# A change to a kernel

A Trainium2 kernel in raw Bass. Each change is traced through the code before it is run; then its result is given, and at the end why.

## The inputs

From the reference program:

~~~python
D_MODEL = 1024
BATCH = 1
SEQ = 512
DEPTH = 1
N_META = 16
D_CONV_GRP = D_MODEL
CONV_WIDTH = 3
CONV_HEADS = 8
SSD_HEADS = 16
SSD_HEAD_DIM = 64
D_SSD = SSD_HEADS * SSD_HEAD_DIM
SSD_GROUPS = 4
D_STATE = 128
SSD_CONV = 4
CHUNK = 128
D_MIX = D_CONV_GRP + D_SSD
SSD_XBC = D_SSD + 2 * SSD_GROUPS * D_STATE
D_IN_PROJ = 3 * D_CONV_GRP + D_SSD + SSD_XBC + SSD_HEADS
N_EXPERTS = 32
TOP_K = 4
D_FF = D_MODEL
SWIGLU_ALPHA = 1.702
SWIGLU_LIMIT = 7.0
MOE_BLOCK = 128
EPS = 1e-5
kernel_name = "hymba_conv_ssd_moe_layer"
_drawn_inputs = setup_inputs
def setup_inputs(seed: int = 0) -> dict:
    key = jax.random.key(seed)
    ks = jax.random.split(key, 24)
    f32 = jnp.float32
    nrm = lambda k, shp, s: jax.random.normal(k, shp, f32) * s
    dt = jnp.exp(jax.random.uniform(ks[9], (DEPTH, SSD_HEADS), f32)
                 * (jnp.log(0.1) - jnp.log(0.001)) + jnp.log(0.001))
    return {
        "x": nrm(ks[0], (BATCH, SEQ, D_MODEL), 1.0),
        "meta_tokens": nrm(ks[1], (N_META, D_MODEL), 1.0),
        "norm_mix_w": 1.0 + nrm(ks[2], (DEPTH, D_MODEL), 0.02),
        "w_in": nrm(ks[3], (DEPTH, D_MODEL, D_IN_PROJ), D_MODEL ** -0.5),
        "conv_short_w": nrm(ks[4], (DEPTH, CONV_WIDTH, D_CONV_GRP), CONV_WIDTH ** -0.5),
        "conv_norm_w": 1.0 + nrm(ks[5], (DEPTH, D_CONV_GRP), 0.02),
        "ssd_conv_w": nrm(ks[6], (DEPTH, SSD_CONV, SSD_XBC), SSD_CONV ** -0.5),
        "ssd_conv_b": nrm(ks[7], (DEPTH, SSD_XBC), 0.01),
        "ssd_dt_bias": dt + jnp.log(-jnp.expm1(-dt)),
        "ssd_a_log": jnp.log(jax.random.uniform(ks[8], (DEPTH, SSD_HEADS), f32, 1.0, 16.0)),
        "ssd_d": 1.0 + nrm(ks[10], (DEPTH, SSD_HEADS), 0.1),
        "ssd_norm_w": 1.0 + nrm(ks[11], (DEPTH, D_SSD), 0.02),
        "w_out": nrm(ks[12], (DEPTH, D_MIX, D_MODEL), D_MIX ** -0.5),
        "norm_ffn_w": 1.0 + nrm(ks[13], (DEPTH, D_MODEL), 0.02),
        "router_w": nrm(ks[14], (DEPTH, D_MODEL, N_EXPERTS), D_MODEL ** -0.5),
        "router_b": nrm(ks[15], (DEPTH, N_EXPERTS), 0.01),
        "w_gate_up": nrm(ks[16], (DEPTH, N_EXPERTS, D_MODEL, 2 * D_FF), D_MODEL ** -0.5),
        "b_gate_up": nrm(ks[17], (DEPTH, N_EXPERTS, 2 * D_FF), 0.01),
        "w_down": nrm(ks[18], (DEPTH, N_EXPERTS, D_FF, D_MODEL), D_FF ** -0.5),
        "b_down": nrm(ks[19], (DEPTH, N_EXPERTS, D_MODEL), 0.01),
        "norm_final_w": 1.0 + nrm(ks[20], (D_MODEL,), 0.02),
    }
def setup_inputs(seed=0):
    import zlib
    import numpy as np
    out = dict(_drawn_inputs(seed))
    spreads = {}
    factors = {'b_gate_up': 8.0, 'b_down': 8.0, 'norm_final_w': 2.946}
    for name, (base, spread) in spreads.items():
        noise = np.random.default_rng([zlib.crc32(name.encode()), seed]).standard_normal(out[name].shape)
        drawn = base * np.exp(spread * noise) if base else spread * noise
        out[name] = __import__('jax').numpy.asarray(drawn.astype(out[name].dtype))
    for name, factor in factors.items():
        out[name] = (out[name] * factor).astype(out[name].dtype)
    return out
~~~

## The kernel

This version passes the check below. Parts that the changes do not touch are left out, as marked.

~~~python
from contextlib import ExitStack
import numpy as np
import concourse.bass as bass
from concourse import mybir
F32 = mybir.dt.float32
F32R = mybir.dt.float32r
BF16 = mybir.dt.bfloat16
I32 = mybir.dt.int32
U32 = mybir.dt.uint32
ALU = mybir.AluOpType
ACT = mybir.ActivationFunctionType
AX_X = mybir.AxisListType.X
ds = bass.ds
P = 128
D = 1024
KC = D // P
META = 16
SEQ = 512
LEN = META + SEQ
TT = SEQ // P
# ... lines 21 to 23 left out
XBC_TILES = 16
EXPERTS, TOPK = 32, 4
EPS = 1e-5
ALPHA, LIMIT = 1.702, 7.0
BLOCK = 96
# ... lines 29 to 35 left out
LANES, LANE = 4, 32
GRANULES = BLOCK // LANE
QUARTER = D // LANES
FF_LANE = D // LANES
FF_BLOCKS = FF_LANE // LANE
SLOTS = 6
HALF = LEN // 2
CHALF = (SEQ + 4) // 2
# ... lines 44 to 51 stand in the diff
class Steps:
    def __init__(self, eng, sem):
        self.eng, self.sem, self.before, self.n = eng, sem, 0, 0
    def done(self, ins):
        ins.then_inc(self.sem, 1)
        self.n += 1
    def settled(self):
        self.eng.wait_ge(self.sem, self.before + self.n)
    def enter(self, i, per):
        self.start, self.per = self.before + self.n, per
        self.before, self.n = i * per + self.start, 0
    def leave(self, times):
        assert self.n == self.per, (self.n, self.per)
        self.before, self.n = self.start + self.per * times, 0
def build(nc, xT_d, xrow_d, par_d, wdt_d, win_d, wout_d, rows_d, rw_d, rb_d, moe_d, bgu_d, bd_d, out_d):
    ctx = ExitStack()
    with ctx:
        def sem(name):
            return ctx.enter_context(nc.semaphore(name))
# ... lines 71 to 76 left out
        yk_d = nc.dram_tensor("expert_rows", [TOPK * SEQ, D], F32).ap()
# ... lines 78 to 83 left out
        late_a = sb("reg_a", [P, XBC_TILES * LEN])
# ... lines 85 to 107 left out
        def view(region, at, *shape):
            n = int(np.prod(shape))
            v = region[:, at:at + n]
            if len(shape) == 2:
                v = v.rearrange("p (a b) -> p a b", a=shape[0])
            if len(shape) == 3:
                v = v.rearrange("p (a b c) -> p a b c", a=shape[0], b=shape[1])
            return v
# ... lines 116 to 142 left out
        h2 = view(late_a, 0, TT, D)
        w_ffn, w_fin = view(reg_k, 0, D), view(reg_k, D, D)
        x_res = view(reg_x, 0, 2, D)
        n2b = view(reg_b, 0, 2, D)
        n2T = view(reg_v, 0, KC, P)
# ... lines 148 to 160 stand in the diff
            return view(ring_r, WOUT_SLOT[r] * PIECE, PIECE)
        def y_hi(t):
# ... lines 163 to 165 left out
        def y_lo(t):
            return view(vcs_r, (2 + t) * SEQ, SEQ)
# ... lines 168 to 175 stand in the diff
        flag = view(late_a, 4928, EXPERTS, BLOCKS_MAX - 1)
        cum = view(late_a, 5120, EXPERTS * (BLOCKS_MAX - 1))
        hit = view(late_a, 5312, EXPERTS * (BLOCKS_MAX - 1))
        hit2 = view(late_a, 5504, EXPERTS * (BLOCKS_MAX - 1))
        gm = view(late_a, 5696, TT, EXPERTS)
        xg = view(moe_f, 5120, GRANULES, QUARTER)
        y_sb = view(moe_f, 1024, GRANULES, QUARTER)
        xT = view(moe_f, 1792, KC, BLOCK)
        glu, up, sig = (view(moe_f, 2560 + n * FF_BLOCKS * BLOCK, FF_BLOCKS, BLOCK) for n in range(3))
# ... lines 185 to 190 stand in the diff
        def yk(m, hf):
            return slot(GU - DN + 2 * m + hf).rearrange("p (k d) -> p k d", k=2)
        y_last = view(moe_f, 6656, D)
        last_gate = view(late_a, 6336, TT, P)
# ... lines 195 to 197 left out
        o_sb = [view(r, n * D, D) for r in (reg_b, reg_x) for n in range(2)]
        par = sb("par", [P, PAR_W])
        wdt = view(reg_x, 0, KC * LANE)
# ... lines 201 to 203 left out
        ident = sb("ident", [P, P])
# ... lines 205 to 220 left out
        gates = sb("gates", [P, TT * TOPK])
        small = sb("small", [P, 8])
        cnt = sb("cnt", [P, EXPERTS])
# ... lines 224 to 230 left out
        idx_next = sb("idx_next", [P, GRANULES * 2], I32)
        idx_kept = [sb(f"idx_kept{n}", [P, GRANULES * 2], I32) for n in range(2)]
# ... lines 233 to 238 stand in the diff
        extra_in = [sem("extra_in0"), sem("extra_in1"), sem("extra_in2")]
# ... lines 240 to 261 left out
        x_res_in, out_done, h2_ready, h2_ss, n2_ready, n2_out = (
            [sem("x_res_in0"), sem("x_res_in1")], sem("out_done"), sem("h2_ready"), sem("h2_ss"), sem("n2_ready"),
# ... lines 264 to 266 left out
            sem("out_hi_ready"), sem("out_lo_ready"), sem("y_hi_ready"), sem("y_lo_ready"))
# ... lines 268 to 274 stand in the diff
            sem("rank_done"), sem("pos_ready"), sem("table_out"), sem("list_ready"), sem("list_out"), sem("list_in"))
# ... lines 276 to 284 left out
        yk_in, o_sum, o_ms, o_ready, out_out = (
            [[sem(f"yk_in{n}_{hf}") for n in range(TT)] for hf in range(2)], sem("o_sum"), sem("o_ms"), sem("o_ready"), sem("out_out"))
# ... lines 287 to 306 left out
        def col(name, at, n=1):
            return par[:, ds(PAR[name] + at, n)]
# ... lines 309 to 312 left out
        def _(sp):
            for n in range(4):
                sp.dma_start(nT[:, 2 * n:2 * n + 2, :], xT_d[:, 2 * n:2 * n + 2, :]).then_inc(xT_in[n], 16)
                if n == 0:
                    sp.dma_start(par[:, :], par_d).then_inc(par_in, 16)
            sp.dma_start(slot(0)[:, 0:KC * 256], win_d[0]).then_inc(w_in[0], 16)
            sp.dma_start(slot(1)[:, 0:KC * 256], win_d[1]).then_inc(w_in[1], 16)
            sp.dma_start(wdt, wdt_d).then_inc(par_in, 16)
# ... lines 321 to 325 left out
            with sp.Fori(1, A_ITER) as i:
                for s in range(2):
                    hold(wl_ready, i * A_TILES - 1 + s)
                    sp.dma_start(slot(s)[:, 0:KC * 256], win_d[ds(2 * i + s, 1)]).then_inc(w_in[s], 16)
            def second(i, waits):
                for s in range(3):
# ... lines 332 to 335 left out
                    sp.dma_start(slot(s)[:, 0:KC * 256], win_d[ds(8 + 3 * i + s, 1)]).then_inc(w_in[s], 16)
# ... lines 337 to 348 left out
            for s in range(4):
                if s < 3:
                    sp.wait_ge(wl_ready, WT_B + B_TILES * (TT - 1) + 4 + s)
                sp.dma_start(slot(s)[:, 0:KC * 256], win_d[8 + 3 * TT + s]).then_inc(w_in[s], 16)
            sp.wait_ge(y_done, TT)
            def wout(r, s):
                sp.dma_start(slot(s)[:, 0:2 * D], wout_d[r]).then_inc(w_in[s], 16)
# ... lines 356 to 370 left out
            for q in range(2):
                sp.dma_start(slot(q), moe_d[0, q]).then_inc(w_in[q], 16)
            for m in range(TT):
                if m == TT - 1:
                    for n in range(4):
                        sp.wait_ge(wout_used, 5 + n)
                        for q in (2 + n, SLOTS + n):
                            sp.dma_start(slot(q), moe_d[0, q]).then_inc(w_in[q], 16)
                    for q in range(SLOTS + 4, PIECES):
                        sp.dma_start(slot(q), moe_d[0, q]).then_inc(w_in[q], 16)
                    sp.dma_start(bias, bgu_d).then_inc(bias_in, 16)
                    sp.dma_start(y_last[BLOCK:P, :], bd_d).then_inc(bd_in, 16)
# ... lines 383 to 385 left out
                sp.wait_ge(n2_ready, m + 1)
                sp.dma_start(n2_d[m * P:(m + 1) * P, :], n2b[:, m % 2, :]).then_inc(n2_out[m % 2], 16)
# ... lines 388 to 399 left out
            def gate_up(j, e, first=0):
                for q in range(first, GU):
                    hold(gu_used, j * GU + (q + 1 - GU))
                    sp.dma_start(slot(q), piece_of(e, q)).then_inc(w_in[q], 16)
# ... lines 404 to 430 left out
            for m in range(TT):
                rows = yk_d.rearrange("(t k) d -> t k d", k=TOPK)[m * P:(m + 1) * P]
                for hf in range(2):
                    sp.dma_start(yk(m, hf), rows[:, 2 * hf:2 * hf + 2, :]).then_inc(yk_in[hf][m], 16)
            for m in range(TT - 1):
                sp.wait_ge(o_ready, m + 1)
                sp.dma_start(out_d[m * P:(m + 1) * P, :], o_sb[m]).then_inc(out_out, 16)
            for hf in range(2):
                c = slice(hf * 512, (hf + 1) * 512)
                sp.wait_ge(o_ready, TT + hf)
                sp.dma_start(out_d[(TT - 1) * P:, c], o_sb[TT - 1][:, c]).then_inc(out_out, 16)
            sp.wait_ge(out_out, 16 * (TT + 1))
        @block.gpsimd
        def _(pool):
# ... lines 445 to 468 left out
            g.iota(v3[:, :, :, 0], pattern=[[P * LANES, TT], [0, TOPK]], base=0, channel_multiplier=LANES).then_inc(consts, 1)
            g.iota(v3[:, :, :, 1], pattern=[[P * TOPK * LANES, TT], [LANES, TOPK]], base=0, channel_multiplier=TOPK * LANES).then_inc(consts, 1)
# ... lines 471 to 505 left out
            pool.wait_ge(table_out, 16 * TT * TOPK)
# ... lines 507 to 510 left out
            def list_rows(base):
                for l in range(LANES):
                    pool.dma_start(idx_raw[l * LANE:(l + 1) * LANE, :],
                                   table_d[ds(base, BLOCK), :].rearrange("(r g) t -> r (g t)", g=GRANULES)).then_inc(idx_in, 16)
            def lane_rows():
                return g.tensor_tensor(idx_next[:, :], idx_raw[:, :], lane_off[:, :], ALU.add)
            def gather():
                for n in range(GRANULES):
                    g.indirect_dma_start(out=xg[:, n, :], out_offset=None, in_=n2_parts,
                                         in_offset=bass.IndirectOffsetOnAxis(
                                             ap=idx_next[:, 2 * n:2 * n + 1].bitcast(U32), axis=0),
                                         bounds_check=SEQ * LANES - 1, oob_is_err=False).then_inc(x_in, 16)
            def scatter():
                for n in range(GRANULES):
                    g.indirect_dma_start(out=yk_parts, in_=y_sb[:, n, :], in_offset=None,
                                         out_offset=bass.IndirectOffsetOnAxis(
                                             ap=idx_now[:, 2 * n + 1:2 * n + 2].bitcast(U32), axis=0),
                                         bounds_check=TOPK * SEQ * LANES - 1, oob_is_err=False).then_inc(y_out, 16)
            def move_rows(to, of):
                g.tensor_copy(to[:, :], of[:, :]).then_inc(idx_moved, 1)
            mid1, mid2 = idx_kept
            list_rows(2 * CAPACITY)
            pool.wait_ge(lane_ready, LANES)
            pool.wait_ge(idx_in, 16 * LANES)
# ... lines 535 to 539 left out
            pool.wait_ge(idx_in, 2 * 16 * LANES)
            g.tensor_tensor(idx_now[:, :], idx_raw[:, :], lane_off[:, :], ALU.add).then_inc(idx_moved, 1)
            pool.wait_ge(idx_moved, 3)
            list_rows(CAPACITY)
            pool.wait_ge(idx_in, 3 * 16 * LANES)
            g.tensor_tensor(mid1[:, :], idx_raw[:, :], lane_off[:, :], ALU.add).then_inc(idx_moved, 1)
# ... lines 546 to 549 left out
            pool.wait_ge(x_in, 16 * GRANULES)
            pool.wait_ge(idx_in, 4 * 16 * LANES)
            lane_rows().then_inc(idx_moved, 1)
            pool.wait_ge(idx_moved, 5)
            pool.sem_inc(y_room, 1)
            pool.wait_ge(first_done, 2)
            for q in range(GRANULES):
                g.iota(tok_iota[q * LANE:(q + 1) * LANE, :], pattern=[[LANES, SEQ]], base=q, channel_multiplier=0,
                       allow_small_or_imprecise_dtypes=True).then_inc(slot_iota_ready, 1)
            pool.wait_ge(slot_iota_ready, 2 + GRANULES)
# ... lines 560 to 578 left out
        def _(act):
# ... lines 580 to 591 left out
            def split(n, done, s, t, here=None):
                if here is not None:
                    act.wait_ge(w_in[s], here)
                if done is not None:
                    act.wait_ge(tile_done, done)
                a.copy(w_hi[:, n % 2, :], slot(s)[:, t * KC * P:(t + 1) * KC * P]).then_inc(wh_ready, 1)
            split(0, None, 0, 0, 16)
            split(1, None, 1, 0, 16)
            for c in range(KC):
                act.wait_ge(norm_ready, c + 1)
                a.copy(n_hi[:, c, :], nT[:, c, :]).then_inc(nh_ready, 1)
# ... lines 603 to 638 left out
            a.copy(b_tok[0:META, :, :].rearrange("p g n -> p (g n)"), bank[0:META, 6, :]).then_inc(meta_b, 1)
            with act.Fori(0, TT) as i:
# ... lines 641 to 656 left out
                a.copy(b_tok.rearrange("p g n -> p (g n)"), bank[:, 6, :]).then_inc(b_ready, 1)
# ... lines 658 to 677 left out
            def out_high(r):
                act.wait_ge(w_in[WOUT_SLOT[r]], 16 * WOUT_USE[r])
# ... lines 680 to 682 left out
                a.copy(out_hi(r), slot(WOUT_SLOT[r])).then_inc(out_hi_ready, 1)
            def y_high(t):
# ... lines 685 to 691 left out
                a.copy(y_hi(t), y_tile(t)).then_inc(y_hi_ready, 1)
# ... lines 693 to 732 left out
            def root(m, between=None):
                act.wait_ge(h2_ready, m + 1)
                a.activation(junk, h2[:, m, :], ACT.Square, accum_out=small[:, m:m + 1]).then_inc(h2_ss, 1)
# ... lines 736 to 738 left out
                a.activation(small[:, m:m + 1], small[:, m:m + 1], ACT.Sqrt).then_inc(rs_root, 1)
# ... lines 740 to 745 left out
            def route(m, turned=False):
# ... lines 747 to 750 left out
                a.copy(lane_sums, bank[:, 2 * m, 0:P]).then_inc(part_ready, 1)
                act.wait_ge(top_ready, m + 1)
                a.activation(gates[:, m * TOPK:(m + 1) * TOPK], top[:, 0:TOPK], ACT.Exp, bias=small[:, 4:5],
                             accum_out=small[:, 5:6]).then_inc(gate_e, 1)
            for m in range(TT - 1):
                root(m)
                route(m)
# ... lines 758 to 769 stand in the diff
            def sigmoid(j):
                act.wait_ge(glu_ready, j + 1)
                a.activation(sig, glu, ACT.Sigmoid, scale=ALPHA).then_inc(sig_ready, 1)
            def evict(j):
# ... lines 774 to 776 left out
                a.copy(y_sb.rearrange("p g x -> p (g x)"), y[:, 0:GRANULES * QUARTER]).then_inc(y_ready, 1)
# ... lines 778 to 788 left out
            a.activation(small[:, 7:8], ones[:, 0:1], ACT.Sqrt).then_inc(rs_root, 1)
            for m in range(TT):
                act.wait_ge(o_sum, m + 1)
                a.activation(junk, o_sb[m], ACT.Square, accum_out=small[:, m:m + 1]).then_inc(h2_ss, 1)
                act.wait_ge(o_ms, m + 1)
                a.activation(small[:, m:m + 1], small[:, m:m + 1], ACT.Sqrt).then_inc(rs_root, 1)
        @block.vector
        def _(dve):
# ... lines 797 to 799 left out
            def rooted(base=None):
                roots[0] += 1
                dve.wait_ge(rs_root, roots[0] if base is None else base)
# ... lines 803 to 841 left out
            steps.done(v.tensor_scalar(dt_raw_t, bank[:, 4, 0:P + META], col("dt_bias", 0), None, ALU.add))
# ... lines 843 to 852 left out
            for lo, hi in ((0, P), (P, P + META)):
                v.tensor_tensor_scan(acs_t[:, lo:hi], ones[:, 0:hi - lo], da_t[:, lo:hi], 0.0,
                                     ALU.mult, ALU.add).then_inc(acs_ready, 1)
# ... lines 856 to 866 left out
            v.tensor_copy(dtk[0:META, 3 * P:], bank[0:META, 7, 3 * P:3 * (P + LANE)]).then_inc(dtk_ready, 1)
# ... lines 868 to 870 left out
            v.tensor_tensor(xw[0:META, :, :], bank[0:META, 4:6, :].rearrange("p a (h d) -> p (a h) d", d=HD),
                            dtk[0:META, 3 * P + LANE:3 * P + LANE + HEADS].unsqueeze(2).to_broadcast([META, HEADS, HD]), ALU.mult).then_inc(meta_x, 1)
# ... lines 873 to 904 left out
            def chunk_step(i, third=True):
# ... lines 906 to 965 left out
                    ins = v.scalar_tensor_tensor(y_ssd[:, t, ds(i * P, P)], chunk[:, t, :], col("ssd_d", t),
                                                 bank[:, 4 + t // 4, (t % 4) * P:(t % 4 + 1) * P], ALU.mult, ALU.add)
# ... lines 968 to 971 left out
                v.tensor_tensor(state.rearrange("p h d -> p (h d)"), state.rearrange("p h d -> p (h d)"),
                                bank[:, 6:8, :].rearrange("p a b -> p (a b)"), ALU.add).then_inc(state_ready, 1)
# ... lines 974 to 1002 left out
                    v.scalar_tensor_tensor(y_ssd[:, 2 * g + t, :], y_ssd[:, 2 * g + t, :], col("ssd_norm", 2 * g + t),
                                           sq[:, 0, 0:SEQ], ALU.mult, ALU.mult).then_inc(ys_ready, 1)
# ... lines 1005 to 1038 left out
            v.tensor_tensor(r3, r3, col("norm_ffn", 0, KC).unsqueeze(2).to_broadcast([P, KC, EXPERTS]), ALU.mult
                            ).then_inc(rw_ready, 1)
# ... lines 1041 to 1047 left out
            ins.then_inc(stack_ready, 1)
# ... lines 1049 to 1052 left out
            def residual(m):
# ... lines 1054 to 1058 left out
                v.tensor_tensor(h2[:, m, :], x_res[:, m % 2, :], bank[:, 2 * m:2 * m + 2, :].rearrange("p a b -> p (a b)"),
                                ALU.add).then_inc(h2_ready, 1)
            def root_mean(m):
                dve.wait_ge(h2_ss, m + 1)
                v.tensor_scalar(small[:, m:m + 1], small[:, m:m + 1], 1.0 / D, EPS, ALU.mult, ALU.add).then_inc(rs_raw, 1)
                rooted()
                steps.done(v.reciprocal(small[:, m:m + 1], small[:, m:m + 1]))
                steps.settled()
            def scaled(m):
# ... lines 1068 to 1075 stand in the diff
                steps.done(v.scalar_tensor_tensor(logit, bank[:, 2 * m + 1, 0:EXPERTS], small[:, m:m + 1], rb[:, :],
                                                  ALU.mult, ALU.add))
# ... lines 1078 to 1087 left out
                v.tensor_scalar(small[:, 4:5], top[:, 0:1], -1.0, None, ALU.mult).then_inc(top_ready, 1)
                dve.wait_ge(hot_ready, (m + 1) * TOPK)
# ... lines 1090 to 1096 left out
            def gated(m):
# ... lines 1098 to 1100 left out
                gm = gates[:, m * TOPK:(m + 1) * TOPK]
                steps.done(v.tensor_scalar(gm, gm, small[:, 6:7], None, ALU.mult))
            def place(m):
# ... lines 1104 to 1112 stand in the diff
                steps.settled()
                pm = pos_f[:, m * TOPK:(m + 1) * TOPK]
                steps.done(v.tensor_reduce(pm, picked, AX_X, ALU.add))
                steps.settled()
                v.tensor_copy(pos_i[:, m * TOPK:(m + 1) * TOPK], pm).then_inc(pos_ready, 1)
# ... lines 1118 to 1127 left out
                    v.tensor_copy(n2T.rearrange("p c t -> p (c t)")[:, 512:], bank[:, 2 * TT - 1, :]).then_inc(h2_in_rest, 1)
                place(m)
# ... lines 1130 to 1154 stand in the diff
            steps.done(ins)
            steps.settled()
# ... lines 1157 to 1186 left out
            dve.sem_inc(gm_ready, 1)
            def x_transposed(n):
# ... lines 1189 to 1195 stand in the diff
            v.tensor_scalar(up_bias, up_bias, 1.0, None, ALU.add).then_inc(bias_ready, 1)
            dve.wait_ge(bias_ready, 1)
            def activations(j, e, follows=True, at=0, last=False):
                def bias_col(k, b):
                    return bias[:, ds(e * (2 * FF_BLOCKS) + (k * FF_BLOCKS + b), 1)]
                gate, lin = (bank[:, at:at + GRANULES, k * FF_LANE:(k + 1) * FF_LANE].rearrange("p g (b r) -> p g b r", r=LANE)
                             for k in range(2))
                dve.wait_ge(gu_used, j * GU + GU)
                dve.wait_ge(act_ready, j + 1)
                v.transpose(glu.rearrange("p b (g r) -> p g b r", g=GRANULES), gate).then_inc(gate_raw, 1)
                v.transpose(up.rearrange("p b (g r) -> p g b r", g=GRANULES), lin).then_inc(gu_free, 1)
                dve.wait_ge(gate_raw, j + 1)
                for b in range(FF_BLOCKS):
                    ins = v.tensor_scalar(glu[:, b, :], glu[:, b, :], bias_col(0, b), LIMIT, ALU.add, ALU.min)
                ins.then_inc(glu_ready, 1)
                if follows:
                    x_transposed(j + 2)
                dve.wait_ge(gu_free, j + 2)
                for b in range(FF_BLOCKS):
                    ins = v.tensor_scalar(up[:, b, :], up[:, b, :], bias_col(1, b), 1.0 - LIMIT, ALU.add, ALU.max)
                ins.then_inc(up_ready, 1)
                dve.wait_ge(up_ready, j + 1)
                dve.wait_ge(glu_ready, j + 1)
                v.scalar_tensor_tensor(up, up, 1.0 + LIMIT, glu, ALU.min, ALU.mult).then_inc(lin_ready, 1)
                dve.wait_ge(lin_ready, j + 1)
                dve.wait_ge(sig_ready, j + 1)
# ... lines 1222 to 1228 stand in the diff
            steps.settled()
            for m in range(TT):
# ... lines 1231 to 1237 stand in the diff
            activations(ahead, last, last=True)
            roots[0] += 1
# ... lines 1240 to 1251 left out
            v.scalar_tensor_tensor(last_of[0:BLOCK, :], tok_iota[0:BLOCK, :], pos_f[0:BLOCK, 0:1], bank[0:BLOCK, 7, :],
                                   ALU.is_equal, ALU.mult).then_inc(diag_ready, 1)
            dve.wait_ge(dn_used, n_blocks * DN + 2 * DN)
            for l in range(2, LANES):
                for n in range(GRANULES):
                    ins = v.tensor_copy(y_last[n * LANE:(n + 1) * LANE, l * QUARTER:(l + 1) * QUARTER], y_of(l, n))
# ... lines 1258 to 1269 stand in the diff
                v.tensor_tensor(o_sb[m], o_sb[m], bank[:, b:b + 2, :].rearrange("p a b -> p (a b)"), ALU.add
                                ).then_inc(o_sum, 1)
# ... lines 1272 to 1280 left out
            for m in range(TT):
                if m + 1 < TT:
                    rows(m + 1)
                dve.wait_ge(h2_ss, TT + m + 1)
                v.tensor_scalar(small[:, m:m + 1], small[:, m:m + 1], 1.0 / D, EPS, ALU.mult, ALU.add).then_inc(o_ms, 1)
# ... lines 1286 to 1289 left out
        def _(pe):
            mm = nc.tensor.matmul
# ... lines 1292 to 1414 left out
            def head_squares(i, t):
                pe.wait_ge(sq_ready, i * 2 + (1 + t))
                pe.wait_ge(free[t], i * 4 + FREE0 + 3)
                mm(pair(t, 0, SEQ), ones[:, :], sqb[:, t, 0:SEQ], start=True, stop=True).then_inc(tile_done, 1)
# ... lines 1419 to 1492 left out
            def logits(m):
                pe.wait_ge(part_ready, m + 1)
                pe.wait_ge(stack_ready, 1)
                mm(bank[:, 2 * m + 1, 0:EXPERTS], lane_sums, stack, start=True, stop=True).then_inc(logit_done, 1)
            def rank(m):
                pe.wait_ge(hot_ready, (m + 1) * TOPK)
                for n in range(m):
                    pe.wait_ge(mb_ready, n + 1)
                    mm(bank[:, 2 * m + 1, EXPERTS:2 * EXPERTS], ones_bf[:, :], m_bf[:, n * EXPERTS:(n + 1) * EXPERTS],
                       start=n == 0, stop=False)
                for k in range(TOPK):
                    ins = mm(bank[:, 2 * m + 1, EXPERTS:2 * EXPERTS], lt_bf[:, :], onehot[:, m * TOPK + k, :],
# ... lines 1505 to 1530 stand in the diff
            ins.then_inc(out_done, 1)
            for m in range(1, TT):
                if m > 1:
                    rank(m - 2)
                for r in range(4, 8):
# ... lines 1536 to 1539 left out
                        ins.then_inc(out_done, 1)
                    if r == 4:
# ... lines 1542 to 1571 stand in the diff
                    opens = first and g * width % 512 == 0
                    for l in range(LANES):
                        ins = mm(out[l * LANE:(l + 1) * LANE, g * width:(g + 1) * width],
                                 x[:, at, g * LANE:(g + 1) * LANE], w[:, l * width:(l + 1) * width],
                                 start=opens, stop=last, skip_group_check=True)
                return ins
            def piece_here(j, q, skipped=0):
                pe.wait_ge(w_in[q], j * 16 + 16 * (HELD[q] + 1 - skipped))
            def gate_up(j, apart=False, skipped=1, x=xT, between=None, at=0):
                pe.wait_ge(xT_ready, j + 1)
                if at == 0:
                    pe.wait_ge(gu_free, j + 1)
                for q in range(GU):
                    if apart and q < 3:
                        pe.wait_ge(extra_in[q], 16)
# ... lines 1587 to 1593 stand in the diff
                pe.wait_ge(y_ready, j + 1)
                for q in range(GU, PIECES):
# ... lines 1596 to 1599 left out
                        piece_here(j, s)
                    for u in range(2):
# ... lines 1602 to 1618 stand in the diff
            n_blocks = pe.value_load(blocks[0:1, 2 * LIST + 4:2 * LIST + 5], min_val=EXPERTS, max_val=LIST - 1)
            pe.wait_ge(diag_ready, TT)
            pe.wait_ge(gu_free, 3)
            for m in range(TT):
                ins = mm(bank[0:BLOCK, 7, m * P:(m + 1) * P], ones[:, 0:BLOCK], last_gate[:, m, :], start=m == 0, stop=m == TT - 1,
                         skip_group_check=True)
# ... lines 1625 to 1646 left out
def kernel(**inputs):
    import concourse.bacc as bacc
    from concourse.bass_utils import run_bass_kernel_spmd
    a = {k: np.asarray(x) for k, x in inputs.items()}
    def chunks(w):
        return w.reshape(-1, P, w.shape[-1]).transpose(1, 0, 2)
    def tiled(w):
# ... lines 1654 to 1659 stand in the diff
    par[:, PAR["norm_mix"]:][:, :8] = columns(a["norm_mix_w"][0])
    par[:, PAR["conv_short"]:][:, :24] = a["conv_short_w"][0].reshape(3, KC, P).transpose(2, 1, 0).reshape(P, 24)
    par[:, PAR["conv_norm"]:][:, :8] = columns(a["conv_norm_w"][0])
    par[:, PAR["ssd_conv"]:][:, :64] = a["ssd_conv_w"][0].reshape(4, XBC_TILES, P).transpose(2, 1, 0).reshape(P, 64)
# ... lines 1664 to 1671 stand in the diff
    w_in = a["w_in"][0]
    c_b, c_c, c_x, z, xbc = 0, D, 2 * D, 3 * D, 4 * D
# ... lines 1674 to 1676 left out
    pairs += [(z + P * m, z + P * n) for m, n in ((0, 2), (1, 3), (4, 5), (6, 7))]
    win = np.stack([tiled(np.concatenate([w_in[:, m:m + P], w_in[:, n:n + P]], axis=1)) for m, n in pairs])
# ... lines 1679 to 1685 stand in the diff
    moe[:, :GU].reshape(EXPERTS, KC, LANES, LANE, LANES, 2, FF_LANE)[...] = wgu.transpose(0, 2, 1, 3, 5, 4, 6)
    wdn = a["w_down"][0].reshape(EXPERTS, LANES, FF_BLOCKS // 2, 2, LANE, D)
# ... lines 1688 to 1695 stand in the diff
    arrays = {f"in_{k}": np.ascontiguousarray(x) for k, x in arrays.items()}
    nc = bacc.Bacc("TRN2", target_bir_lowering=False, num_devices=1)
    args = [nc.dram_tensor(k, x.shape, mybir.dt.from_np(x.dtype), kind="ExternalInput").ap() for k, x in arrays.items()]
    out = nc.dram_tensor("out_0", (SEQ, D), F32, kind="ExternalOutput").ap()
# ... lines 1700 to 1702 left out
~~~

## The check

Each version is built for the chip and then run in the instruction-level simulator with its race detector on. The run must end, and the outputs must be finite and agree with the reference within bounds. A version can fail by a data race, a semaphore race, a deadlock, NaN or inf, wrong values, a read of memory that it has not written, or a refusal by the build. The simulator fills memory that was never written with NaN and refuses most reads of bytes that still belong to an earlier tile.

## Change 1, to the kernel above

~~~diff
--- before.py
+++ after.py
@@ -44,8 +44,7 @@
 PAR = {}
 _n = 0
 for _name, _w in (("norm_mix", 8), ("conv_short", 24), ("conv_norm", 8), ("ssd_conv", 64), ("ssd_bias", 16),
-                  ("ssd_d", 8), ("ssd_norm", 8), ("dt_bias", 1), ("a_log", 1), ("norm_ffn", 8),
-                  ("norm_lanes", 8)):
+                  ("ssd_d", 8), ("ssd_norm", 8), ("dt_bias", 1), ("a_log", 1), ("norm_ffn", 8)):
     PAR[_name] = _n
     _n += _w
 PAR_W = _n
@@ -148,13 +147,11 @@
         junk = view(late_a, 5824, D)
         onehot = view(late_a, 4096, TT * TOPK * EXPERTS // 2).bitcast(BF16).rearrange("p (a b) -> p a b", a=TT * TOPK)
         slot_iota = view(late_a, 8192, BLOCK)
-        chosen = view(late_a, 7456, TT, BLOCK)
+        chosen = view(late_a, 6848, TT, 2, BLOCK)
         lane_sums = view(late_a, 7840, P)
         stack = view(late_a, 8288, EXPERTS)
         slot_iota1 = view(late_a, 8320, BLOCK)
         own = view(late_a, 8416, TT, 2)
-        chosen1 = view(late_a, 6848, TT, BLOCK)
-        x_first = view(late_a, 5824, D)
         def out_hi(r):
             return view(late_r, r * PIECE, PIECE) if r < 4 else view(ring2_r, (r - 4) * PIECE, PIECE)
         def out_lo(r):
@@ -168,8 +165,6 @@
         def y_tile(t):
             return y_conv[:, t, :] if t < KC else y_ssd[:, t - KC, :]
         x0T = view(moe_f, 8448, KC, BLOCK)
-        def turned_out(hf):
-            return x_first[0:BLOCK, :].rearrange("p (b l r) -> p l b r", b=KC, l=LANES)[:, 2 * hf:2 * hf + 2]
         posb = view(late_a, 4608, TT, EXPERTS)
         picked = view(late_a, 4736, TOPK, EXPERTS)
         logit = view(late_a, 4864, EXPERTS)
@@ -185,6 +180,12 @@
         bias = view(moe_f, 6144, EXPERTS * 2 * FF_BLOCKS)
         act_t = view(moe_f, 7680, FF_BLOCKS, BLOCK)
         act_last = view(moe_f, 8448, FF_BLOCKS, BLOCK)
+        def h2_lane(m, l):
+            return h2[:, m, :].rearrange("p (b l r) -> p l b r", b=KC, l=LANES)[:, l]
+        def lane_of(row, l):
+            return row[:, l * QUARTER:(l + 1) * QUARTER].rearrange("p (b r) -> p b r", b=KC)
+        def token_columns(m, b):
+            return h2[:, m, b * P:(b + 1) * P]
         def y_of(l, n):
             at = n * QUARTER
             return bank[l * LANE:(l + 1) * LANE, 3 + at // 512, at % 512:at % 512 + QUARTER]
@@ -233,6 +234,7 @@
         idx_now = sb("idx_now", [P, GRANULES * 2], I32)
         lane_off = sb("lane_off", [P, GRANULES * 2], I32)
         bank = ctx.enter_context(nc.psum_tensor("bank", [P, 8, 512], F32))
+        turned = bank[:, 0:4, :].rearrange("p k (h s) -> p (k h) s", h=2)
         xT_in = [sem(f"xT_in{n}") for n in range(4)]
         par_in, rows_in, router_in = sem("par_in"), sem("rows_in"), sem("router_in")
         w_in = [sem(f"w_in{s}") for s in range(PIECES)]
@@ -268,7 +270,7 @@
         counted, rw_ready, lanes_done, part_ready, h2_in_rest, hot_ready, mb_ready, chosen_ready, first_done, slot_iota_ready = (
             sem("counted"), sem("rw_ready"), sem("lanes_done"), sem("part_ready"), sem("h2_in_rest"), sem("hot_ready"), sem("mb_ready"),
             sem("chosen_ready"), sem("first_done"), sem("slot_iota_ready"))
-        first_kept, first_turned, stack_ready, xT_half = [sem("first_kept0"), sem("first_kept1")], sem("first_turned"), sem("stack_ready"), sem("xT_half")
+        stack_ready, xT_half = sem("stack_ready"), sem("xT_half")
         n2T_done, n2T_ready, logit_done, top_ready, gate_e = (
             sem("n2T_done"), sem("n2T_ready"), sem("logit_done"), sem("top_ready"), sem("gate_e"))
         rank_done, pos_ready, table_out, list_ready, list_out, list_in = (
@@ -758,12 +760,6 @@
             steps.done(a.activation(small[:, 7:8], eps_col[:, :], ACT.Sqrt))
             root(3, lambda: turned_rows(3))
             route(3, True)
-            act.wait_ge(first_done, 1)
-            act.wait_ge(h2_ss, TT)
-            a.copy(turned_out(0), bank[0:BLOCK, 0, :].rearrange("p (l b r) -> p l b r", l=2, b=KC)).then_inc(first_kept[0], 1)
-            act.wait_ge(first_done, 2)
-            act.wait_ge(first_turned, 2)
-            a.copy(turned_out(0), bank[0:BLOCK, 3, :].rearrange("p (l b r) -> p l b r", l=2, b=KC)).then_inc(first_kept[0], 1)
             act.wait_ge(gmT_done, 1)
             a.copy(last_of[BLOCK:P, :], bank[0:EXPERTS, 4, :]).then_inc(gmT_ready, 1)
             act.sem_inc(y_ready, 1)
@@ -1068,8 +1064,10 @@
                 dve.wait_ge(rows_in, 16)
                 if m >= 2:
                     dve.wait_ge(n2_out[m % 2], 16)
-                v.scalar_tensor_tensor(n2b[:, m % 2, :], h2[:, m, :], small[:, m:m + 1], w_ffn, ALU.mult, ALU.mult
-                                       ).then_inc(n2_ready, 1)
+                for l in range(LANES):
+                    ins = v.scalar_tensor_tensor(lane_of(n2b[:, m % 2, :], l), h2_lane(m, l), small[:, m:m + 1], lane_of(w_ffn, l),
+                                                 ALU.mult, ALU.mult)
+                ins.then_inc(n2_ready, 1)
             def choose(m):
                 dve.wait_ge(logit_done, m + 1)
                 dve.wait_ge(router_in, 32)
@@ -1104,9 +1102,9 @@
                 dve.wait_ge(rank_done, m + 1)
                 steps.done(v.tensor_tensor(posb[:, m, :], bank[:, 2 * m + 1, EXPERTS:2 * EXPERTS], iota_cap[:, :], ALU.add))
                 steps.settled()
-                v.tensor_scalar(chosen[:, m, :], slot_iota, posb[:, m, 0:1], own[:, m, 0:1], ALU.is_equal, ALU.mult
+                v.tensor_scalar(chosen[:, m, 0, :], slot_iota, posb[:, m, 0:1], own[:, m, 0:1], ALU.is_equal, ALU.mult
                                 ).then_inc(chosen_ready, 1)
-                v.tensor_scalar(chosen1[:, m, :], slot_iota1, posb[:, m, 1:2], own[:, m, 1:2], ALU.is_equal, ALU.mult
+                v.tensor_scalar(chosen[:, m, 1, :], slot_iota1, posb[:, m, 1:2], own[:, m, 1:2], ALU.is_equal, ALU.mult
                                 ).then_inc(chosen_ready, 1)
                 steps.done(v.tensor_tensor(picked, onehot[:, m * TOPK:(m + 1) * TOPK, :],
                                            posb[:, m, :].unsqueeze(1).to_broadcast([P, TOPK, EXPERTS]), ALU.mult))
@@ -1130,25 +1128,21 @@
             root_mean(3)
             choose(3)
             place(3)
-            scaled(3)
-            dve.wait_ge(first_done, 1)
-            v.tensor_copy(turned_out(1), bank[0:BLOCK, 1, :].rearrange("p (l b r) -> p l b r", l=2, b=KC)).then_inc(first_kept[1], 1)
-            def turned_in(to, before):
+            def turned_in(to, e):
                 for n in range(2):
-                    dve.wait_ge(first_turned, before + n + 1)
-                    v.tensor_tensor(to[:, 4 * n:4 * n + 4, :], bank[:, 5 + n, 0:4 * BLOCK].rearrange("p (b s) -> p b s", b=4),
-                                    col("norm_lanes", 4 * n, 4).unsqueeze(2).to_broadcast([P, 4, BLOCK]), ALU.mult
+                    dve.wait_ge(first_done, n + 1)
+                    v.tensor_tensor(to[:, 4 * n:4 * n + 4, :], turned[:, 4 * n:4 * n + 4, e * BLOCK:(e + 1) * BLOCK],
+                                    col("norm_ffn", 4 * n, 4).unsqueeze(2).to_broadcast([P, 4, BLOCK]), ALU.mult
                                     ).then_inc(xT_half, 1)
             turned_in(x0T, 0)
             dve.sem_inc(xT_ready, 1)
             dve.sem_inc(gu_free, 1)
             dve.sem_inc(act_ready, 1)
-            dve.wait_ge(first_done, 2)
-            v.tensor_copy(turned_out(1), bank[0:BLOCK, 4, :].rearrange("p (l b r) -> p l b r", l=2, b=KC)).then_inc(first_kept[1], 1)
+            scaled(3)
             gated(3)
             steps.settled()
             dve.wait_ge(counted, 1)
-            steps.done(v.tensor_copy(cnt[:, :], bank[:, 7, 2 * EXPERTS:3 * EXPERTS]))
+            steps.done(v.tensor_copy(cnt[:, :], bank[:, 4, 0:EXPERTS]))
             steps.settled()
             for b in range(1, BLOCKS_MAX):
                 ins = v.tensor_scalar(flag[:, :, b - 1], cnt[:, :], float(b * BLOCK), None, ALU.is_gt)
@@ -1189,7 +1183,7 @@
                 dve.wait_ge(x_in, n * (16 * GRANULES) - 32 * GRANULES)
                 v.transpose(xT.rearrange("p b (g r) -> p g b r", g=GRANULES),
                             xg.rearrange("p g (b r) -> p g b r", r=LANE)).then_inc(xT_ready, 1)
-            turned_in(xT, 2)
+            turned_in(xT, 1)
             dve.sem_inc(xT_ready, 1)
             dve.wait_ge(bias_in, 16)
             up_bias = bias.rearrange("p (n k b) -> p n k b", k=2, b=FF_BLOCKS)[:, :, 1, :]
@@ -1222,7 +1216,7 @@
                 if not last:
                     dve.wait_ge(dn_used, j * DN + 2 * DN)
                 v.tensor_tensor(act_last if last else act_t, up, sig, ALU.mult).then_inc(act_ready, 1)
-            activations(0, 0, False)
+            activations(0, 0, False, at=5)
             dve.wait_ge(list_in, 16)
             n_blocks = dve.value_load(blocks[0:1, 2 * LIST + 4:2 * LIST + 5], min_val=EXPERTS, max_val=LIST - 1)
             last = dve.value_load(blocks[0:1, ds((n_blocks - 1) * 2 + 1, 1)], min_val=0, max_val=EXPERTS - 1)
@@ -1231,7 +1225,7 @@
                 v.tensor_scalar(last_gate[:, m, :], ident[:, :], gm[:, m, ds(last, 1)], None, ALU.mult).then_inc(diag_ready, 1)
             def expert_of(j):
                 return dve.value_load(blocks[0:1, ds(2 * j + 1, 1)], min_val=0, max_val=EXPERTS - 1)
-            activations(1, 1, at=5)
+            activations(1, 1)
             ahead = dve.value_load(blocks[0:1, 2 * LIST + 5:2 * LIST + 6], min_val=EXPERTS - 1, max_val=LIST - 2)
             with dve.Fori(2, ahead) as j:
                 activations(j, expert_of(j))
@@ -1258,12 +1252,13 @@
             ins.then_inc(diag_ready, 1)
             def rows(m):
                 dve.wait_ge(yk_in[1][m], 16)
-                acc = h2[:, m, :]
-                for k in range(2, TOPK):
-                    steps.done(v.scalar_tensor_tensor(o_sb[m], yk(m, 1)[:, k - 2, :], gates[:, m * TOPK + k:m * TOPK + k + 1], acc,
+                gate = [gates[:, m * TOPK + k:m * TOPK + k + 1] for k in range(TOPK)]
+                for l in range(LANES):
+                    steps.done(v.scalar_tensor_tensor(lane_of(o_sb[m], l), lane_of(yk(m, 1)[:, 0, :], l), gate[2], h2_lane(m, l),
                                                       ALU.mult, ALU.add))
-                    steps.settled()
-                    acc = o_sb[m]
+                steps.settled()
+                steps.done(v.scalar_tensor_tensor(o_sb[m], yk(m, 1)[:, 1, :], gate[3], o_sb[m], ALU.mult, ALU.add))
+                steps.settled()
             def total(m):
                 dve.wait_ge(part_done, m + 1)
                 b = PART_BANK[m]
@@ -1505,26 +1500,19 @@
                              start=m == 0 and k == 0, stop=k == TOPK - 1)
                 ins.then_inc(rank_done, 1)
             def counts():
-                out = bank[:, 2 * TT - 1, 2 * EXPERTS:3 * EXPERTS]
+                out = bank[:, 4, 0:EXPERTS]
                 for n in range(TT - 1):
                     mm(out, ones_bf[:, :], m_bf[:, n * EXPERTS:(n + 1) * EXPERTS], start=n == 0, stop=False)
                 for k in range(TOPK):
                     ins = mm(out, ones_bf[:, :], onehot[:, (TT - 1) * TOPK + k, :], start=False, stop=k == TOPK - 1)
                 ins.then_inc(counted, 1)
-            def pick_first(m, hf):
-                pe.wait_ge(chosen_ready, 2 * m + 1)
-                return mm(bank[0:BLOCK, hf, :], chosen[:, m, :], h2[:, m, hf * 512:(hf + 1) * 512], start=m == 0, stop=m == TT - 1)
-            def pick_second(m, hf):
-                pe.wait_ge(chosen_ready, 2 * m + 2)
-                return mm(bank[0:BLOCK, 3 + hf, :], chosen1[:, m, :], h2[:, m, hf * 512:(hf + 1) * 512], start=m == 0, stop=m == TT - 1)
-            def turn_picked(nth):
-                for n in range(2):
-                    pe.wait_ge(first_kept[n], nth)
+            def pick(m):
+                pe.wait_ge(chosen_ready, max(4, 2 * m + 2))
                 for b in range(KC):
-                    ins = nc.tensor.transpose(bank[:, 5 + b // 4, (b % 4) * BLOCK:(b % 4 + 1) * BLOCK],
-                                              x_first[0:BLOCK, b * P:(b + 1) * P], ident[0:BLOCK, 0:BLOCK])
-                    if b % 4 == 3:
-                        ins.then_inc(first_turned, 1)
+                    ins = mm(turned[:, b, 0:2 * BLOCK], token_columns(m, b), chosen[:, m, :, :].rearrange("p e s -> p (e s)"),
+                             start=m == 0 and b % 2 == 0, stop=m == TT - 1, skip_group_check=True)
+                    if m == TT - 1 and b % 4 == 3:
+                        ins.then_inc(first_done, 1)
             pe.wait_ge(consts, 12)
             for r in range(4, 8):
                 ins = out_proj(r, 0)
@@ -1542,30 +1530,18 @@
                         n2_transposes(m - 1)
                     if r == 5:
                         logit_parts(m - 1)
-                        if m > 1:
-                            pick_first(m - 2, 0)
                     if r == 6:
                         logits(m - 1)
-                        if m > 1:
-                            pick_first(m - 2, 1)
-            pe.wait_ge(part_ready, TT - 1)
-            pick_second(0, 0)
-            pick_second(0, 1)
+            pick(0)
             n2_transposes(3)
             rank(2)
-            pick_second(1, 0)
+            pick(1)
             logit_parts(3)
-            pick_second(1, 1)
             logits(3)
-            pick_first(2, 0)
-            pick_first(2, 1)
+            pick(2)
             rank(3)
-            pick_second(2, 0)
-            pick_first(3, 0)
-            pick_first(3, 1).then_inc(first_done, 1)
             counts()
-            pick_second(2, 1)
-            turn_picked(1)
+            pick(3)
             def lanes(first_bank, width, x, at, w, first, last):
                 out = bank[:, first_bank:first_bank - (-GRANULES * width // 512), :].rearrange("p a b -> p (a b)")
                 for g in range(GRANULES):
@@ -1587,7 +1563,7 @@
                     else:
                         piece_here(j, q, skipped if q < 3 else 0)
                     lanes(at, 2 * FF_LANE, x, q, extra[q] if apart and q < 3 else slot(q), q == 0, q == GU - 1).then_inc(gu_used, 1)
-                    if between is not None and q == 4:
+                    if between is not None and q == 3:
                         between()
             def down(j, moved=0, x=act_t):
                 pe.wait_ge(act_ready, j + 2)
@@ -1602,17 +1578,15 @@
                         b = 2 * (q - GU) + u
                         ins = lanes(3, QUARTER, x, b, slot(s)[:, u * D:(u + 1) * D], b == 0, b == FF_BLOCKS - 1)
                     ins.then_inc(dn_used, 1)
-            pick_second(3, 0)
-            pick_second(3, 1).then_inc(first_done, 1)
-            pe.wait_ge(xT_half, 2)
-            gate_up(0, skipped=0, x=x0T, between=lambda: turn_picked(2))
+            pe.wait_ge(xT_half, 1)
+            gate_up(0, skipped=0, x=x0T, at=5, between=lambda: pe.wait_ge(xT_half, 2))
             pe.sem_inc(dn_used, 2 * DN)
             pe.wait_ge(gm_ready, 1)
             for m in range(TT):
                 ins = nc.tensor.transpose(bank[0:EXPERTS, 4, m * P:(m + 1) * P], gm[:, m, :], ident[:, :])
             ins.then_inc(gmT_done, 1)
             pe.wait_ge(xT_half, 4)
-            gate_up(1, apart=True, at=5)
+            gate_up(1, apart=True)
             pe.wait_ge(gmT_ready, 1)
             down(0)
             pe.wait_ge(list_in, 16)
@@ -1654,6 +1628,7 @@
         return w.reshape(KC, P, 2, P).transpose(1, 2, 0, 3).reshape(P, -1)
     def columns(x):
         return x.reshape(-1, P).T
+    by_block = np.arange(D).reshape(LANES, KC, LANE).transpose(1, 0, 2).reshape(-1)
     x = a["x"].reshape(SEQ, D)
     tokens = np.concatenate([a["meta_tokens"], x], axis=0)
     par = np.zeros((P, PAR_W), np.float32)
@@ -1664,8 +1639,7 @@
     par[:, PAR["ssd_bias"]:][:, :16] = columns(a["ssd_conv_b"][0])
     par[:, PAR["ssd_d"]:][:, :8] = columns(np.repeat(a["ssd_d"][0], HD))
     par[:, PAR["ssd_norm"]:][:, :8] = columns(a["ssd_norm_w"][0])
-    par[:, PAR["norm_ffn"]:][:, :8] = columns(a["norm_ffn_w"][0])
-    par[:, PAR["norm_lanes"]:][:, :8] = a["norm_ffn_w"][0].reshape(LANES, KC, LANE).transpose(0, 2, 1).reshape(P, KC)
+    par[:, PAR["norm_ffn"]:][:, :8] = columns(a["norm_ffn_w"][0][by_block])
     for l in range(LANES):
         par[l * LANE:l * LANE + HEADS, PAR["dt_bias"]] = a["ssd_dt_bias"][0]
         par[l * LANE:l * LANE + HEADS, PAR["a_log"]] = a["ssd_a_log"][0]
@@ -1679,7 +1653,7 @@
     wdt = np.zeros((P, KC, LANE), np.float32)
     wdt[:, :, :HEADS] = chunks(w_in[:, 6 * D:6 * D + HEADS])
     wdt = wdt.reshape(P, -1)
-    wout = a["w_out"][0].reshape(8, 2, P, D).transpose(0, 2, 1, 3).reshape(8, P, 2 * D)
+    wout = a["w_out"][0][:, by_block].reshape(8, 2, P, D).transpose(0, 2, 1, 3).reshape(8, P, 2 * D)
     rows = np.broadcast_to(np.concatenate([a["norm_ffn_w"][0], a["norm_final_w"]]), (P, 2 * D))
     moe = np.zeros((EXPERTS, PIECES, P, PIECE), np.float32)
     wgu = a["w_gate_up"][0].reshape(EXPERTS, LANES, KC, LANE, 2, LANES, FF_LANE)
@@ -1688,8 +1662,8 @@
     moe[:, GU:].reshape(EXPERTS, FF_BLOCKS // 2, LANES, LANE, 2, D)[...] = wdn.transpose(0, 2, 1, 4, 3, 5)
     bgu = a["b_gate_up"][0].reshape(EXPERTS, 2, LANES, FF_BLOCKS, LANE).transpose(2, 4, 0, 1, 3).reshape(P, -1)
     arrays = {
-        "xT": chunks(tokens.T), "xrow": x, "par": par, "wdt": wdt, "w_in": win, "w_out": wout, "rows": rows,
-        "router_w": chunks(a["router_w"][0]).reshape(P, -1),
+        "xT": chunks(tokens.T), "xrow": x[:, by_block], "par": par, "wdt": wdt, "w_in": win, "w_out": wout, "rows": rows,
+        "router_w": chunks(a["router_w"][0][by_block]).reshape(P, -1),
         "router_b": np.broadcast_to(a["router_b"][0], (P, EXPERTS)), "moe": moe,
         "b_gate_up": bgu, "b_down": a["b_down"][0],
     }
~~~

### Trace

**Step 1. Hunks in order.**
- `PAR`: drops `norm_lanes`; `PAR_W` shrinks by 8.
- Views: `chosen` becomes [P,4,2,96] at late_a 6848..7616; `chosen1`, `x_first`, `turned_out` go.
- New helpers: `h2_lane`, `lane_of`, `token_columns`.
- `turned`: eight 256-column strips over banks 0-3.
- Semaphores: `first_kept`, `first_turned` go.
- ACT: two PSUM copies and four of their waits go.
- `scaled`: four lane operations, one increment.
- `place`: writes both halves of `chosen`.
- DVE: `scaled(3)` moves behind `turned_in`, which now reads `turned`; `cnt` reads bank 4.
- `activations(0)` moves to `at=5`, `activations(1)` to 0; `rows` splits by lane.
- PE: `pick(m)` replaces the old picks; `counts` goes to bank 4; `gate_up(0)` to banks 5-7, `gate_up(1)` to 0-2; `between` runs after q == 3.
- Host: `by_block` permutes w_out columns, xrow, router rows and `norm_ffn`.

**Step 2. Do all users agree on the permutation?** `by_block` sends new position (b,l,r) to original l*256+b*32+r. The residual adds permuted xrow to projections with permuted w_out columns, so h2 is permuted. `tokens` is built from unpermuted `x`, so the first norm is unaffected. Chunk b of h2 holds l*256+b*32+r at column l*32+r. The expert weights, through `wgu.transpose(0, 2, 1, 3, 5, 4, 6)`, put that row in piece b, partition l*32+r. These match. `columns(norm[by_block])[p,b]` equals the old `norm_lanes` value. Router rows and the norm column multiplying `r3` are permuted alike.

**Step 3. Where must natural order return?** In `scaled`, `h2_lane(m,l)` picks (b,r) of lane l from "(b l r)", and the output and `w_ffn` use l*256+(b r). So n2b is natural, as the gathers need. `rows` does the same for `o_sb`: k=2 in four lanes, then `settled`, then k=3 in place. Expert rows, `b_down` and the final norm stay natural. All operands are [P,8,32] in SBUF. h2's other printed uses fit too: `Square` does not depend on order, and `residual` was traced above.

**Step 4. `pick` shapes and flags.** lhsT is [128 tokens,128], rhs [128,192] contiguous, output [128,192] at strip b, columns 0..191 of 256. Two strips share a bank and none crosses one. At m=0, b=0 opens bank 0. Then b=1 has start False: its bits are clear, so it overwrites, and likewise in banks 1, 2 and 3. At m=1..3 all add. The Trainium skill's PSUM page makes this idiom sound for disjoint columns in one bank when only the first matmul there clears. The intervening printed matmuls, `rank(2)` and `rank(3)`, open banks 5 and 7; `logits(3)` bank 7; `counts` bank 4. The output of `n2_transposes(3)` is in left-out lines; its DVE reader takes bank 7. Nothing printed places it in 0-3.

**Step 5. Are banks 0-3 free at `pick(0)`?** It waits `chosen_ready` 4, the second increment of `place(1)`. Before that, `place(1)` read bank 3 and ran `steps.settled()`. `place(0)` and both residuals are earlier. ACT's `lane_sums` reads of banks 0 and 2 precede the `part_ready` waits of `logits(0)` and `logits(1)`, on PE itself. The wait can be met: `rank(1)` is issued in the m=3 pass, and the old code waited for `place(1)`'s first increment inside that pass. `pick(2)` needs 6: `rank(2)` stands ahead of it. `pick(3)` needs 8: `rank(3)` stands ahead. No cycle appears.

**Step 6. `first_done`.** It rises at b=3 and b=7 of m=3. The first means banks 0-1 are final; DVE reads `turned[:, 0:4]`, exactly those, while PE writes 2-3. The second releases banks 2-3. Each `turned_in` has one PSUM input and one SBUF broadcast. Pool waits for 2 before its iota; all picks have ended by then.

**Step 7. Does `counts` in bank 4 meet another user?** Earlier uses are residual(2) and ACT's lane sums of m=2, settled before `logits(2)`. DVE reads it after `counted`, and `settled` follows before `gm_ready`; PE writes the gmT transposes to bank 4 only after `gm_ready`. ACT reads them after `gmT_done`, and `down(0)` waits `gmT_ready`. `down(0)` also takes bank 3, freed by `xT_half` 4.

**Step 8. `gate_up(0)` in banks 5-7 without the `gu_free` wait.** lanes(5, 512) covers 5, 6, 7. The guard is `pe.wait_ge(xT_half, 1)`. That increment comes from a DVE operation behind `place(3)`, whose bank 7 read is settled; bank 5 reads are behind `place(2)`. ACT's bank 6 read precedes `logits(3)`. Pieces q=0..3 read `x0T[:, 0:4]`, covered by `xT_half` 1; after q == 3 PE waits for 2, before q=4 reads the second half. The early `dve.sem_inc(xT_ready, 1)` is therefore not what the data rests on.

**Step 9. Could `gate_up(1)` deadlock on `gu_free`?** It waits 2. DVE's sem_inc gives 1; `activations(0)` gives 2 after `gu_used` 8, which `gate_up(0)` supplied. The DVE path there passes `turned_in(xT, 1)`, needing only `first_done` 2. Then `gu_free` 2, `sig_ready` and `dn_used` 2*DN (given by PE's sem_inc) are met. ACT reaches the sigmoid after gmT, which PE issues before `gate_up(1)`. Banks 0-2 are free after `xT_half` 4. `activations(1)` then raises `gu_free` to 3, which lets block 2 into bank 0. Bank 7's later matmul waits `gu_free` 3, after the reads of 5-7 too.

**Step 10. Moved `scaled(3)`.** `small[:, 3:4]` was settled in `root_mean(3)`; printed lines rewrite it only at the end. SP's wait on `n2_ready` 4 stands behind the expert-0 piece loads that `gate_up(0)` needs, and neither `pick` nor `turned_in` needs n2. The first three lane operations carry no increment; the skill's VectorE page says the next op does not start until the pipe empties and the queue is strict FIFO, so the fourth's completion covers them.

**Step 11. Bytes.** `chosen` 6848..7616 lies between junk (5824..6848) and `lane_sums` (7840). Columns 7232..7456 are newly used; a view in left-out lines could lie there. `tok_iota` and `last_of`, whose views are not printed, are first written after `first_done` 2 and `gmT_done`, both behind the picks. With `x_first` gone, ACT's removed waits protected only its own copies. `last_gate` over junk follows the `h2_ss` wait in `root_mean(3)`.

**Step 12. Weighing.** No fault was found. The riskiest new access is `pick(0)` opening banks 0-3 together; `pe.wait_ge(chosen_ready, max(4, 2*m+2))` closes it. Remaining doubt lies in the unprinted `n2_transposes` bank and unprinted late_a views. The forecast is that the version will pass.

Verdict before the run: it passes the check (chance of passing: 84 in 100).

### Result

The version passed the check. It also gave the right result on a Trainium2 chip.

## Why change 1 passed

A near version failed with a data race:

~~~text
PsumBankConflict: PSUM bank conflict (core 0): DVE READ(bank) and the earlier PE WRITE(bank) both use PSUM bank 0, partitions 0-31, and nothing orders them: the earlier instruction is PE instruction #2769 and engine DVE is only synchronized with PE instructions through #2763.
Prior Instruction I-5284 :  PE Matmult out=[dt.float32@bank_set+352:[[4096, 128], [1, 96]]] in=[dt.float32@reg_a_set+7520:[[8448, 128], [1, 96]], dt.float32@reg_a_set+3200:[[8448, 128], [1, 128]]] start_tensor_calc=False stop_tensor_calc=True tile_size=(128, 128) tile_position=(0, 0) 
[cut]
~~~

From that version to this one:

~~~diff
--- before.py
+++ after.py
@@ -555,5 +555,5 @@
             pool.wait_ge(idx_moved, 5)
             pool.sem_inc(y_room, 1)
-            pool.wait_ge(first_done, 4)
+            pool.wait_ge(first_done, 2)
             for q in range(GRANULES):
                 g.iota(tok_iota[q * LANE:(q + 1) * LANE, :], pattern=[[LANES, SEQ]], base=q, channel_multiplier=0,
@@ -1131,5 +1131,5 @@
             def turned_in(to, e):
                 for n in range(2):
-                    dve.wait_ge(first_done, 2 * e + n + 1)
+                    dve.wait_ge(first_done, n + 1)
                     v.tensor_tensor(to[:, 4 * n:4 * n + 4, :], turned[:, 4 * n:4 * n + 4, e * BLOCK:(e + 1) * BLOCK],
                                     col("norm_ffn", 4 * n, 4).unsqueeze(2).to_broadcast([P, 4, BLOCK]), ALU.mult
@@ -1507,9 +1507,8 @@
                     ins = mm(out, ones_bf[:, :], onehot[:, (TT - 1) * TOPK + k, :], start=False, stop=k == TOPK - 1)
                 ins.then_inc(counted, 1)
-            def pick(m, e0=0, e1=2):
-                pe.wait_ge(chosen_ready, max(4, 2 * m + e1))
+            def pick(m):
+                pe.wait_ge(chosen_ready, max(4, 2 * m + 2))
                 for b in range(KC):
-                    ins = mm(turned[:, b, e0 * BLOCK:e1 * BLOCK], token_columns(m, b),
-                             chosen[:, m, e0:e1, :].rearrange("p e s -> p (e s)"),
+                    ins = mm(turned[:, b, 0:2 * BLOCK], token_columns(m, b), chosen[:, m, :, :].rearrange("p e s -> p (e s)"),
                              start=m == 0 and b % 2 == 0, stop=m == TT - 1, skip_group_check=True)
                     if m == TT - 1 and b % 4 == 3:
@@ -1543,6 +1542,5 @@
             rank(3)
             counts()
-            pick(3, 0, 1)
-            pick(3, 1, 2)
+            pick(3)
             def lanes(first_bank, width, x, at, w, first, last):
                 out = bank[:, first_bank:first_bank - (-GRANULES * width // 512), :].rearrange("p a b -> p (a b)")
~~~

The narrowest place is the handover of banks 0-3 from PE to DVE. `turned` puts two 256-column strips in each bank, and each strip holds both experts, 96 columns each. `pick(3)` now writes both experts of a strip in one matmul. `first_done` therefore rises to 1 only after b=3, when PE has no more pick writes to banks 0-1, and to 2 after b=7, when banks 2-3 are finished too. Behind `dve.wait_ge(first_done, n + 1)` DVE then reads only finished banks.

The near version issued `pick(3, 0, 1)` and then `pick(3, 1, 2)`. The first call already raised `first_done` to 1 and 2, so `turned_in(x0T, 0)` could start while the second call wrote expert 1. The message's PE write fits: offset 352 is 256+96, strip b=1, expert 1, in bank 0; `reg_a_set+7520` is 6848+3*192+96, m=3, second half; 3200 is h2 of m=3, b=1. The reader is `turned_in(x0T, 0)` with n=0: DVE is synchronized through #2763, six matmuls before #2769, which is b=3 of the first call, where `first_done` rises to 1.

Its columns differ from those written. The PSUM page decides: two engines may not use one bank and quadrant together, whichever addresses they touch. The message reports the same rule.

The trace in hindsight. The forecast was right. Step 6 decided it: after the first increment banks 0-1 are final, and DVE reads only those. Step 10 is false where it takes "the next op does not start until the pipe empties" as proof that "the fourth's completion covers them": the VectorE page says a next op that is not held starts earlier, and that the drain is not a data-visibility fence. The strict FIFO queue that the step cites with it stands on the PSUM page, not on the VectorE page. Other counts recompute. The pass settles, for the simulator, the doubts in steps 4 and 11 about the bank of `n2_transposes` and late_a columns 7232 to 7456, which rested on left-out lines.

To carry over. To be sound when one PSUM bank and quadrant holds results for two consumers, check that the increment releasing the bank follows the last matmul into any part of it, not just into the columns that the reader takes, or that each later matmul into it waits for the reader.
